# A change to a kernel

A Trainium2 kernel in Tile for eight cores. Each change is traced through the code before it is run; then its result is given, and at the end why.

## The inputs

From the reference program:

~~~python
D_MODEL = 1024
BATCH = 1
SEQ = 1024
DEPTH = 1
N_META = 16
HEAD_DIM = 64
CONV_WIDTH = D_MODEL // 4
CONV_HEADS = CONV_WIDTH // HEAD_DIM
CONV_K = 3
POOL_WIDTH = D_MODEL // 4
POOL_WINDOWS = (2, 4, 8, 16)
N_POOL_GROUPS = len(POOL_WINDOWS)
PG = POOL_WIDTH // N_POOL_GROUPS
ATTN_WIDTH = D_MODEL // 2
ATTN_HEADS = ATTN_WIDTH // HEAD_DIM
MIX_WIDTH = CONV_WIDTH + POOL_WIDTH + ATTN_WIDTH
IN_WIDTH = 3 * CONV_WIDTH + POOL_WIDTH + 3 * ATTN_WIDTH
D_FF = 4 * D_MODEL
Q_BLOCK = 128
EPS = 1e-6
SPLITS = (CONV_WIDTH, 2 * CONV_WIDTH, 3 * CONV_WIDTH,
          3 * CONV_WIDTH + POOL_WIDTH,
          3 * CONV_WIDTH + POOL_WIDTH + ATTN_WIDTH,
          3 * CONV_WIDTH + POOL_WIDTH + 2 * ATTN_WIDTH)
kernel_name = "hybrid_conv_pool_stickbreak_trunk"
_drawn_inputs = setup_float32
def setup_float32(seed: int = 0) -> dict:
    key = jax.random.key(0)
    ks = jax.random.split(key, 12)
    f32 = jnp.float32
    nrm = lambda k, s: jax.random.normal(k, s, f32)
    return {
        "x": nrm(ks[0], (BATCH, SEQ, D_MODEL)),
        "meta_tokens": nrm(ks[1], (N_META, D_MODEL)),
        "g_mix": 1.0 + 0.02 * nrm(ks[2], (DEPTH, D_MODEL)),
        "w_in": nrm(ks[3], (DEPTH, D_MODEL, IN_WIDTH)) * D_MODEL ** -0.5,
        "w_conv": nrm(ks[4], (DEPTH, CONV_K, CONV_WIDTH)) * CONV_K ** -0.5,
        "w_pool": nrm(ks[5], (DEPTH, N_POOL_GROUPS, PG, PG)) * PG ** -0.5,
        "pool_scale": 1.0 + 0.02 * nrm(ks[6], (DEPTH, POOL_WIDTH)),
        "w_out": nrm(ks[7], (DEPTH, MIX_WIDTH, D_MODEL)) * MIX_WIDTH ** -0.5,
        "g_mlp": 1.0 + 0.02 * nrm(ks[8], (DEPTH, D_MODEL)),
        "w_up": nrm(ks[9], (DEPTH, D_MODEL, D_FF)) * D_MODEL ** -0.5,
        "w_down": nrm(ks[10], (DEPTH, D_FF, D_MODEL)) * D_FF ** -0.5,
        "g_final": 1.0 + 0.02 * nrm(ks[11], (D_MODEL,)),
    }
def setup_float32(seed=0):
    import zlib
    import numpy as np
    out = dict(_drawn_inputs(seed))
    spreads = {}
    factors = {'meta_tokens': 2.744,
     'g_mix': 2.988,
     'pool_scale': 31.506,
     'g_mlp': 13.403,
     'g_final': 7.973}
    for name, (base, spread) in spreads.items():
        noise = np.random.default_rng([zlib.crc32(name.encode()), seed]).standard_normal(out[name].shape)
        drawn = base * np.exp(spread * noise) if base else spread * noise
        out[name] = __import__('jax').numpy.asarray(drawn.astype(out[name].dtype))
    for name, factor in factors.items():
        out[name] = (out[name] * factor).astype(out[name].dtype)
    return out
def setup_inputs():
    return {k: jnp.asarray(v).astype(jnp.bfloat16) for k, v in setup_float32(0).items()}
~~~

## The kernel

This version passes the check below.

~~~python
from contextlib import ExitStack
import numpy as np
import concourse.bass as bass
from concourse import mybir
from concourse.libnrt import PhysicalAddress, logical_to_physical_core_id
from concourse.masks import make_identity
from concourse.replica_groups import get_dma_mask_from_physical
F32 = mybir.dt.float32
BF = mybir.dt.bfloat16
AF = mybir.ActivationFunctionType
ALU = mybir.AluOpType
ET = mybir.EngineType
EPS = 1e-6
GROUP = [list(range(8))]
def input_shard_spec():
    return {
        "w_up": (None, None, "hbm"),
        "w_down": (None, None, "hbm"),
        "w_out": (None, None, "hbm"),
        "g_mlp": (None, "hbm"),
        "pool_scale": (None, "hbm"),
        "w_conv": (None, None, "hbm"),
        "w_pool": (None, "hbm", None, None),
        "g_final": ("hbm",),
    }
def target(arm, rank):
    logical = arm.logical - arm.logical % 8 + rank
    phys = logical_to_physical_core_id(logical, arm.node_id_4)
    mask = get_dma_mask_from_physical(arm.pa.phys, phys)
    return PhysicalAddress.from_phys(phys, node_id=arm.node_id_4), mask
def pieces_of(m):
    n = -(-(16 + 128 * m) // 512)
    base, extra = divmod(m, n)
    sizes = [base + (1 if j >= n - extra else 0) for j in range(n)]
    cuts, at = [], 0
    for s in sizes:
        cuts.append((at, at + s))
        at += s
    return cuts
def kernel(tc, ins, outs):
    nc = tc.nc
    x, meta, w_in = ins["x"], ins["meta_tokens"], ins["w_in"]
    w_up, w_down, w_out = ins["w_up"], ins["w_down"], ins["w_out"]
    out = outs[0]
    V, S, G, T, Y = nc.vector, nc.scalar, nc.gpsimd, nc.tensor, nc.sync
    pid = Y.partition_id()
    par = Y.snap(pid % 2)
    opar = Y.snap(1 - par)
    pair = Y.snap(pid // 2)
    pid_v = V.partition_id()
    xcol = V.snap((pid_v % 2) * 512)
    pid_g = G.partition_id()
    win_g = G.snap((pid_g // 2) * 1024)
    pid_s = S.partition_id()
    win_s = S.snap((pid_s // 2) * 1024)
    coef = np.zeros((2, 128, 4), np.float32)
    for p in range(2):
        for half in range(2):
            w = (2, 4, 8, 16)[2 * p + half]
            coef[p, 64 * half : 64 * half + 64] = (w >= 4, w >= 8, w >= 16, 1.0 / w)
    coef_d = nc.inline_tensor(coef.reshape(256, 4))
    es = ExitStack()
    sb = es.enter_context(tc.sbuf_pool(name="sb", bufs=1))
    ring2 = es.enter_context(tc.sbuf_pool(name="ring2", bufs=2))
    ring3 = es.enter_context(tc.sbuf_pool(name="ring3", bufs=3))
    xpool = es.enter_context(tc.sbuf_pool(name="xp", bufs=5))
    xT = sb.tile([128, 9, 8, 128], BF, name="xT")
    yr = [sb.tile([128, 8, 64], BF, name=f"yr{t}") for t in range(2)]
    ycp_o = sb.tile([128, 2, 2, 128], BF, name="ycp_o")
    hT_o = [sb.tile([128, 4, 128], BF, name=f"hT_o{t}") for t in range(2)]
    hs_o = sb.tile([128, 2], F32, name="hs_o")
    mT_o = [[sb.tile([128, 8, 128], BF, name=f"mT_o{t}{i}") for i in range(2)] for t in range(2)]
    og = [
        sb.tile([128, 8, n + 1], mybir.dt.int32, name=f"og{i}") for i, n in enumerate((256, 128, 80, 48))
    ]
    with es, tc.collective(
        replica_groups=GROUP,
        shared_outs=[
            xT[:, 5:9], yr[0][:], yr[1][:], ycp_o[:], hT_o[0][:], hT_o[1][:], hs_o[:],
            *[m[:] for mt in mT_o for m in mt], *[o[:] for o in og],
        ],
        sems=15,
    ) as cc, tc.manual_schedule():
        S_X, S_A2A, S_YCP, S_H, S_HS, S_M, S_G = 0, 1, 3, 4, 6, 7, 11
        def pair_send(dst, src, sem):
            for arm in tc.SwitchCoreId([ET.Pool]):
                pa, mask = target(arm, (arm.logical % 8) ^ 1)
                cc.remote_dma(
                    dst, src, remote_sem=cc.sems[sem], pid=pa.pnc, routing_id=pa.rid, dma_engine_mask=mask
                )
                cc.wait_inc(cc.sems[sem], bin(mask).count("1"), acquire=[dst])
        recent = []
        def load(dst, src, paced=True):
            i = Y.dma_start(out=dst, in_=src)
            if paced and len(recent) >= 3:
                tc.add_manual_dep(
                    i.ins, recent[-3].ins.name,
                    mybir.DependencyInfo(mybir.DependencyClass.Sync, mybir.DependencyReason.DATA),
                    reason="pace",
                )
            recent.append(i)
            return i
        warm = sb.tile([1, 1], F32, name="warm")
        V.memset(warm[:], 0.0)
        xts = []
        def load_x(i):
            t_ = xpool.tile([128, 1024], BF, name="xt")
            load(t_[:], x[0, 128 * i : 128 * i + 128, :], False)
            xts.append(t_)
        load_x(0)
        S.activation(warm[:], warm[:], AF.Sigmoid)
        pg = sb.tile([8, 128], BF, name="pg")
        xm = sb.tile([16, 1024], BF, name="xm")
        S.dma_start(out=pg[:], in_=ins["g_mix"][0].rearrange("(a b) -> a b", b=128))
        S.dma_start(out=xm[:], in_=meta[:, :])
        ident = sb.tile([128, 128], BF, name="ident")
        make_identity(nc, ident[:])
        wblk = sb.tile([128, 128], BF, name="wblk")
        V.memset(wblk[:], 0.0)
        xo = sb.tile([128, 2, 512], BF, name="xo")
        xq = x[0].rearrange("(t q p) d -> q p t d", t=2, p=128)
        own = xpool.tile([128, 1024], BF, name="xt")
        load(own[:], xq[bass.ds(pair, 1), :, 1, :].rearrange("o p d -> (o p) d"), False)
        load_x(1)
        w_ina = w_in[0].rearrange("(a p) n -> p a n", p=128)
        wqkv = sb.tile([128, 8, 192], BF, name="wqkv")
        def load_w(c):
            load(wqkv[:, :, 64 * c : 64 * c + 64], w_ina[:, :, bass.ds(pid * 64 + (1024 + 512 * c), 64)], False)
        load_w(1)
        load_x(2)
        load_w(0)
        load_x(3)
        load_w(2)
        prow = sb.tile([8, 128], BF, name="prow")
        cf = sb.tile([128, 4], F32, name="cf")
        load(prow[5:8, :], ins["w_conv"][0], False)
        load(prow[4:5, :], ins["pool_scale"][:, :], False)
        load(cf[:], coef_d[:][bass.ds(par * 128, 128), :], False)
        for g in range(2):
            load(wblk[64 * g : 64 * g + 64, 64 * g : 64 * g + 64], ins["w_pool"][0, g], False)
        load(prow[0:4, :], ins["g_mlp"][0].rearrange("(a b) -> a b", b=128), False)
        wcp = [ring2.tile([128, 4, 512], BF, name="wcp") for _ in range(2)]
        for c in (2, 1, 0, 3):
            for h in range(2):
                load(
                    wcp[h][:, :, 128 * c : 128 * c + 128],
                    w_ina[:, 4 * h : 4 * h + 4, bass.ds(par * 128 + 256 * c, 128)],
                )
        load(xo[:], xq[bass.ds(pair, 1), :, :, bass.ds(par * 512, 512)].rearrange("o p t d -> (o p) t d"))
        wo = sb.tile([128, 8, 512], BF, name="wo")
        wor = w_out[0]
        for k, row in enumerate((par * 128, par * 128 + 256, opar * 128, opar * 128 + 256)):
            load(wo[:, k, :], wor[bass.ds(row, 128), :])
        for h in range(2):
            load(
                wo[:, 4 + 2 * h : 6 + 2 * h, :],
                wor[512 + 256 * h : 768 + 256 * h, :].rearrange("(a p) n -> p a n", p=128),
            )
        gf = sb.tile([128, 512], BF, name="gf")
        load(gf[:], ins["g_final"][0:512].partition_broadcast(128))
        wu = [sb.tile([128, 8, 512], BF, name=f"wu{i}") for i in range(4)]
        w_upa = w_up[0].rearrange("(a p) n -> p a n", p=128)
        for i in range(4):
            for half, p_ in ((0, par), (1, opar)):
                for q in range(2):
                    load(
                        wu[i][:, 4 * half + 2 * q : 4 * half + 2 * q + 2, :],
                        w_upa[:, bass.ds(p_ * 4 + 2 * q, 2), 512 * i : 512 * i + 512],
                    )
        w_dna = w_down[0].rearrange("(a p) n -> p a n", p=128)
        wd = []
        def load_wd(i, tile_):
            p_ = par if i < 4 else opar
            for q in range(2):
                load(
                    tile_[:, 1024 * q : 1024 * q + 1024].rearrange("p (a n) -> p a n", a=2),
                    w_dna[:, bass.ds(p_ * 16 + (4 * (i % 4) + 2 * q), 2), :],
                )
            wd.append(tile_)
        for i in range(4):
            load_wd(i, sb.tile([128, 2048], BF, name=f"wd{i}"))
        mask = sb.tile([128, 512], BF, name="mask")
        G.memset(mask[:], 0.0)
        G.affine_select(
            out=mask[:, 384:512], in_=mask[:, 384:512], pattern=[[-1, 128]], compare_op=ALU.is_gt, fill=1.0, base=0,
            channel_multiplier=1,
        )
        eps = sb.tile([128, 1], F32, name="eps")
        G.memset(eps[:], EPS)
        mhalf = sb.tile([128, 8], F32, name="mhalf")
        G.memset(mhalf[:], -0.5)
        VV = sb.tile([128, 9, 64], BF, name="VV")
        G.memset(VV[:, 0, :], 0.0)
        NB = 3
        aa = [sb.tile([128, 9 * 128], BF, name=f"aa{i}") for i in range(NB)]
        for a_ in aa:
            G.memset(a_[:, 16:128], 0.0)
        mm = es.enter_context(tc.psum_pool(name="mm", bufs=3))
        pt = es.enter_context(tc.psum_pool(name="pt", bufs=2))
        pz = es.enter_context(tc.psum_pool(name="pz", bufs=2))
        pv = es.enter_context(tc.psum_pool(name="pv", bufs=1))
        ss = sb.tile([128, 6], F32, name="ss")
        rs = sb.tile([128, 6], F32, name="rs")
        srcs = [xm, *xts, own]
        junks = []
        def stat(i):
            n = 16 if i == 0 else 128
            junk = sb.tile([128, 1024], BF, name="junk") if not junks else junks[0]
            junks.append(junk)
            S.activation(junk[0:n, :], srcs[i][0:n, :], AF.Square, accum_out=ss[0:n, i : i + 1])
        def rstd(i):
            n = 16 if i == 0 else 128
            G.tensor_scalar(rs[0:n, i : i + 1], ss[0:n, i : i + 1], 1.0 / 1024, EPS, ALU.mult, ALU.add)
            G.tensor_tensor(rs[0:n, i : i + 1], rs[0:n, i : i + 1], mhalf[0:n, 0:1], ALU.pow)
        xgs = sb.tile([128, 4, 128], BF, name="xgs")
        gm = sb.tile([128, 8], F32, name="gm")
        pc = sb.tile([128, 8], F32, name="pc")
        def params(dst, src):
            pc_p = pt.tile([128, 8], BF, name="tp")
            T.transpose(pc_p[:], src[:], ident[0:8, 0:8])
            V.tensor_copy(dst[:], pc_p[:])
        xns = {}
        tps = {}
        def scaled(i):
            n = 16 if i == 0 else 128
            xn = ring2.tile([128, 1024], BF, name="xn")
            if i == 5:
                V.tensor_scalar(xn[:, 0:512], own[:, bass.ds(xcol, 512)], rs[:, 5:6], None, ALU.mult)
            else:
                V.tensor_scalar(xn[0:n, :], srcs[i][0:n, :], rs[0:n, i : i + 1], None, ALU.mult)
            xns[i] = xn
        def transposed(i):
            n = 16 if i == 0 else 128
            tp = pt.tile([128, 8, 128], BF, name="tp")
            for k in range(4 if i == 5 else 8):
                T.transpose(tp[:, k, 0:n], xns[i][0:n, 128 * k : 128 * k + 128], ident[0:n, 0:n])
            tps[i] = tp
        def gained(i):
            n = 16 if i == 0 else 128
            if i == 5:
                V.tensor_copy(xgs[:], tps[i][:, 0:4, :])
            elif i in (2, 3):
                S.copy(xT[:, i, :, :], tps[i][:])
            else:
                V.tensor_copy(xT[:, i, :, 128 - n : 128], tps[i][:, :, 0:n])
        def scale_w(c0, c1):
            w_ = wqkv[:, :, c0:c1]
            V.tensor_tensor(w_, w_, gm[:].unsqueeze(2).broadcast_to([128, 8, c1 - c0]), ALU.mult)
        def scale_xw():
            for k in range(8):
                V.tensor_scalar(xw[:, k, 1], xw[:, k, 1], gm[:, k : k + 1], None, ALU.mult)
        def send_x():
            inc = cc.remote_dma_broadcast_einops(
                xT[:, 5:9].rearrange("p j (h k) t -> p (j h) (k t)", h=2), xgs[:].rearrange("p k t -> p (k t)"),
                remote_sem=cc.sems[S_X], repeat="R p f -> S p R f",
            )
            cc.wait_inc(cc.sems[S_X], inc, acquire=[xT[:, 5:9]])
        QT = sb.tile([64, 1024], BF, name="QT")
        KT = sb.tile([64, 1040], BF, name="KT")
        def project_meta():
            kp = mm.tile([128, 512], F32, name="mm")
            for k in range(8):
                T.matmul(
                    kp[0:64, 0:16], lhsT=wqkv[:, k, 64:128], rhs=xT[:, 0, k, 112:128],
                    start=(k == 0), stop=(k == 7),
                )
            for k in range(8):
                T.matmul(
                    kp[0:16, 64:128], lhsT=xT[:, 0, k, 112:128], rhs=wqkv[:, k, 128:192],
                    start=(k == 0), stop=(k == 7),
                )
            S.copy(KT[:, 0:16], kp[0:64, 0:16])
            S.copy(VV[0:16, 0, :], kp[0:16, 64:128])
        def project_qk(t0, nt):
            n = 128 * nt
            qk = mm.tile([128, 512], F32, name="mm")
            for k in range(8):
                T.matmul(
                    qk[:, 0:n].rearrange("p (t n) -> p t n", t=nt), lhsT=wqkv[:, k, 0:128],
                    rhs=xT[:, 1 + t0 : 1 + t0 + nt, k, :], start=(k == 0), stop=(k == 7),
                )
            S.copy(QT[:, 128 * t0 : 128 * t0 + n], qk[0:64, 0:n])
            V.tensor_copy(KT[:, 16 + 128 * t0 : 16 + 128 * t0 + n], qk[64:128, 0:n])
        def project_v(t0, nt):
            vp = mm.tile([128, 512], F32, name="mm")
            for t in range(nt):
                for k in range(8):
                    T.matmul(
                        vp[:, 64 * t : 64 * t + 64], lhsT=xT[:, 1 + t0 + t, k, :], rhs=wqkv[:, k, 128:192],
                        start=(k == 0), stop=(k == 7),
                    )
            S.copy(VV[:, 1 + t0 : 1 + t0 + nt, :].rearrange("p a b -> p (a b)"), vp[:, 0 : 64 * nt])
        ysrc = [sb.tile([128, 8, 64], BF, name=f"ysrc{t}") for t in range(2)]
        blocks = {}
        pieces = []
        for i in range(8):
            for b0, b1 in reversed(pieces_of(i + 1)):
                pieces.append((i, b0, b1))
        def stage_a(s):
            i, b0, b1 = pieces[s]
            diag = b1 == i + 1
            k0 = 0 if b0 == 0 else 16 + 128 * b0
            k1 = 16 + 128 * b1
            n = k1 - k0
            if diag:
                P_ = ring2.tile([128, 1041], F32, name="P")
                blocks[i] = P_
                V.memset(P_[:, k1 : k1 + 1], 1.0)
            P_ = blocks[i]
            a_ = aa[i % NB]
            z = pz.tile([128, 512], F32, name="z")
            T.matmul(z[:, 0:n], lhsT=QT[:, 128 * i : 128 * i + 128], rhs=KT[:, k0:k1], start=True, stop=True)
            p_ = ring2.tile([128, 512], F32, name="p")
            S.activation(p_[:, 0:n], z[:, 0:n], AF.Sigmoid, scale=-0.125)
            V.tensor_tensor_scan(
                P_[:, k0:k1][:, ::-1], p_[:, 0:n][:, ::-1], (mask[:, 512 - n : 512] if diag else p_[:, 0:n])[:, ::-1],
                1.0 if diag else P_[:, k1 : k1 + 1], ALU.mult, ALU.max if diag else ALU.bypass,
            )
            if b0 == 0:
                G.tensor_tensor(a_[:, 0:16], P_[:, 1:17], P_[:, 0:16], ALU.subtract)
            kk = 16 + 128 * b0
            G.tensor_tensor(
                a_[:, 128 + 128 * b0 : 128 + 128 * b1], P_[:, kk + 1 : k1 + 1], P_[:, kk:k1], ALU.subtract
            )
        aTs = {}
        yvs = {}
        def stage_b(s):
            i, b0, b1 = pieces[s]
            lo = 0 if b0 == 0 else b0 + 1
            nb = b1 + 1 - lo
            tp = pt.tile([128, 8, 128], BF, name="tp")
            for b in range(nb):
                T.transpose(tp[:, b, :], aa[i % NB][:, 128 * (lo + b) : 128 * (lo + b) + 128], ident[:])
            aT = ring3.tile([128, 5, 128], BF, name="aT")
            if s > 10:
                V.tensor_copy(aT[:, 0:nb, :], tp[:, 0:nb, :])
            else:
                S.copy(aT[:, 0:nb, :], tp[:, 0:nb, :])
            aTs[s] = aT
        def stage_c(s):
            i, b0, b1 = pieces[s]
            lo = 0 if b0 == 0 else b0 + 1
            nb = b1 + 1 - lo
            diag = b1 == i + 1
            if diag:
                yvs[i] = pv.tile([128, 64], F32, name="av")
            for b in reversed(range(nb)):
                T.matmul(
                    yvs[i][:], lhsT=aTs[s][:, b, :], rhs=VV[:, lo + b, :], start=(diag and b == nb - 1),
                    stop=(lo + b == 0),
                )
            if lo == 0:
                s0 = 2 * (i % 4)
                S.copy(ysrc[i // 4][:, s0 : s0 + 2, :], yvs[i][:].unsqueeze(1).broadcast_to([128, 2, 64]))
        def send_y(t):
            inc = cc.remote_dma_broadcast_einops(
                yr[t][:], ysrc[t][:], remote_sem=cc.sems[S_A2A + t], rearrange="R p S f -> S p R f"
            )
            cc.wait_inc(cc.sems[S_A2A + t], inc, acquire=[yr[t][:]])
        dg = sb.tile([128, 3, 128], BF, name="dg")
        ycp = sb.tile([128, 2, 2, 128], BF, name="ycp")
        cx = sb.tile([128, 2, 130], F32, name="cx")
        cs = sb.tile([128, 2, 130], BF, name="cs")
        cb = sb.tile([128, 2, 128], F32, name="cb")
        pin = sb.tile([128, 2, 144], F32, name="pin")
        xf = xT[:].rearrange("p j k t -> p (j k t)")
        def conv_weights():
            for j in range(3):
                G.tensor_scalar(dg[:, j, :], ident[:], pc[:, 5 + j : 6 + j], 1.0, ALU.mult, ALU.mult)
        xw = sb.tile([128, 8, 2, 144], BF, name="xw")
        def window(t):
            for first, n, at in ((0, 16, 112), (1, 128, 0)):
                base = 1024 * (4 * t + first)
                if t == 0:
                    src = xf[:, bass.ds(win_g + base, 1024)].rearrange("p (k n) -> p k n", k=8)[:, :, at : at + n]
                    gb = gm[:].unsqueeze(2).broadcast_to([128, 8, n])
                    G.tensor_tensor(xw[:, :, t, 16 * first : 16 * first + n], src, gb, ALU.mult)
                else:
                    src = xf[:, bass.ds(win_s + base, 1024)].rearrange("p (k n) -> p k n", k=8)[:, :, at : at + n]
                    S.copy(xw[:, :, t, 16 * first : 16 * first + n], src)
        def cproj(c, halo):
            n = 128 + halo
            ps_ = mm.tile([128, 512], F32, name="mm")
            pst = ps_[:, 0 : 2 * n].rearrange("p (t n) -> p t n", t=2)
            for k in range(8):
                T.matmul(
                    pst, lhsT=wcp[k // 4][:, k % 4, 128 * c : 128 * c + 128], rhs=xw[:, k, :, 16 - halo : 144],
                    start=(k == 0), stop=(k == 7),
                )
            return pst
        def conv_a():
            S.copy(cx[:], cproj(2, 2))
        def conv_b():
            V.tensor_mul(cs[:], cproj(1, 2), cx[:])
        def conv_c():
            S.copy(cb[:], cproj(0, 0))
        def conv_d():
            S.copy(pin[:], cproj(3, 16))
        wsum = [sb.tile([128, 2, 144], F32, name=f"wsum{w}") for w in (2, 4, 8, 16)]
        pooled = sb.tile([128, 2, 128], BF, name="pooled")
        def window_sums(steps):
            for i in steps:
                src, w = wsum[i - 1], 1 << i
                if i == 0:
                    V.tensor_tensor(wsum[0][:, :, 1:144], pin[:, :, 1:144], pin[:, :, 0:143], ALU.add)
                elif i < 4:
                    V.scalar_tensor_tensor(
                        wsum[i][:, :, 2 * w - 1 : 144], src[:, :, w - 1 : 144 - w], cf[:, i - 1 : i],
                        src[:, :, 2 * w - 1 : 144], ALU.mult, ALU.add,
                    )
                else:
                    V.scalar_tensor_tensor(
                        pooled[:], src[:, :, 16:144], cf[:, 3:4], pin[:, :, 16:144], ALU.mult, ALU.subtract
                    )
        def conv_e():
            cvp = mm.tile([128, 512], F32, name="mm")
            cv = cvp[:, 0:256].rearrange("p (t n) -> p t n", t=2)
            for j in range(3):
                T.matmul(cv, lhsT=dg[:, j, :], rhs=cs[:, :, j : j + 128], start=(j == 0), stop=(j == 2))
            V.tensor_mul(ycp[:, 0, :, :], cv, cb[:])
        def conv_f():
            plp = mm.tile([128, 512], F32, name="mm")
            pl = plp[:, 0:256].rearrange("p (t n) -> p t n", t=2)
            T.matmul(pl, lhsT=wblk[:], rhs=pooled[:], start=True, stop=True)
            V.tensor_scalar(ycp[:, 1, :, :], pl, pc[:, 4:5], None, ALU.mult)
        h32 = sb.tile([128, 2, 512], F32, name="h32")
        hs = sb.tile([128, 2], F32, name="hs")
        hTm = [sb.tile([128, 4, 128], BF, name=f"hTm{t}") for t in range(2)]
        hps = {}
        def h_cp(t, ks):
            if t not in hps:
                hps[t] = mm.tile([128, 512], F32, name="mm")
            for k in ks:
                src = ycp if k < 2 else ycp_o
                T.matmul(hps[t][:], lhsT=src[:, k % 2, t, :], rhs=wo[:, k, :], start=(k == 0), stop=(t == 0 and k == 3))
        yTs = {}
        def y_transpose(t):
            tp = pt.tile([128, 8, 128], BF, name="tp")
            for c in range(4):
                T.transpose(tp[:, c, :], yr[t][:, 2 * c : 2 * c + 2, :].rearrange("p a b -> p (a b)"), ident[:])
            yT = ring2.tile([128, 512], BF, name="hb")
            (S.copy if t == 0 else V.tensor_copy)(yT[:], tp[:, 0:4, :].rearrange("p a b -> p (a b)"))
            yTs[t] = yT
        hbs = {}
        def h_attn(t):
            for c in range(4):
                T.matmul(
                    hps[t][:], lhsT=yTs[t][:, 128 * c : 128 * c + 128], rhs=wo[:, 4 + c, :], start=False,
                    stop=(t == 1 and c == 3),
                )
        def h_out(t):
            hp = hps[t]
            hb = ring2.tile([128, 512], BF, name="hb")
            V.tensor_add(hb[:], hp[:], xo[:, t, :])
            V.tensor_add(h32[:, t, :], hp[:], xo[:, t, :])
            hbs[t] = hb
        def h_transpose(t):
            if t == 0:
                tp = pz.tile([128, 512], F32, name="z")[:].bitcast(BF).rearrange("p (k n) -> p k n", k=8)
            else:
                tp = pt.tile([128, 8, 128], BF, name="tp")
            for k in range(4):
                T.transpose(tp[:, k, :], hbs[t][:, 128 * k : 128 * k + 128], ident[:])
            for k in range(4):
                V.tensor_scalar(hTm[t][:, k, :], tp[:, k, :], pc[:, k : k + 1], None, ALU.mult)
            pair_send(hT_o[t][:], hTm[t][:], S_H + t)
        def h_stat(t):
            junk = ring2.tile([128, 512], BF, name="hb")
            S.activation(junk[:], h32[:, t, :], AF.Square, accum_out=hs[:, t : t + 1])
        mT = [[sb.tile([128, 8, 128], BF, name=f"mT{t}{i}") for i in range(2)] for t in range(2)]
        ups = {}
        def mlp_up(t, g, half, js=(0, 1)):
            if (t, g) not in ups:
                pool, name = (pz, "z") if g else (mm, "mm")
                ups[t, g] = [pool.tile([128, 512], F32, name=name) for _ in range(2)]
            for j in js:
                for kk in range(4 * half, 4 * half + 4):
                    src = hTm[t] if half == 0 else hT_o[t]
                    for f in range(4):
                        T.matmul(
                            ups[t, g][j][:, 128 * f : 128 * f + 128],
                            lhsT=wu[2 * g + j][:, kk, 128 * f : 128 * f + 128], rhs=src[:, kk % 4, :],
                            start=(kk == 0 and f == 0), stop=(kk == 7), skip_group_check=True,
                        )
        def up_out(t, g):
            for j in range(2):
                rl = ring2.tile([128, 512], F32, name="p")
                S.activation(rl[:], ups[t, g][j][:], AF.Relu)
                V.tensor_mul(
                    mT[t][g][:, 4 * j : 4 * j + 4, :].rearrange("p a b -> p (a b)"), rl[:], rl[:]
                )
            pair_send(mT_o[t][g][:], mT[t][g][:], S_M + 2 * t + g)
        r2 = sb.tile([128, 2], F32, name="r2")
        dps = {}
        def mlp_down(i, ks, t, c0, n):
            if i not in dps:
                dps[i] = mm.tile([128, 512], F32, name="mm")
            for k in ks:
                src = mT[t][k // 8] if k < 16 else mT_o[t][(k - 16) // 8]
                at = 512 * (k % 4) + c0
                T.matmul(
                    dps[i][:, 0:n], lhsT=src[:, k % 8, :], rhs=wd[k // 4][:, at : at + n],
                    start=(k == 0), stop=(k == 31),
                )
        def send_out(i, t, c0, n):
            h2 = ring2.tile([128, 512], F32, name="p")
            V.scalar_tensor_tensor(
                h2[:, 0:n], dps[i][:, 0:n], r2[:, t : t + 1], h32[:, t, c0 : c0 + n], ALU.mult, ALU.add
            )
            og_s = sb.tile([128, n // 2 + 1], mybir.dt.int32, name=f"og_s{i}")
            junk = ring2.tile([128, 512], BF, name="hb")
            m = n // 2
            S.activation(junk[:, 0:n], h2[:, 0:n], AF.Square, accum_out=og_s[:, m : m + 1].bitcast(F32))
            V.tensor_mul(og_s[:, 0:m].bitcast(BF), h2[:, 0:n], gf[:, c0 : c0 + n])
            inc = cc.remote_dma_broadcast_einops(
                og[i][:], og_s[:, 0 : m + 1], remote_sem=cc.sems[S_G + i], repeat="R p f -> S p R f"
            )
            cc.wait_inc(cc.sems[S_G + i], inc, acquire=[og[i][:]])
        def finish(t, parts):
            st = sb.tile([128, 4], F32, name=f"st{t}")
            sp = sb.tile([128, 4, 2, len(parts)], F32, name=f"sp{t}")
            for j, (i, c0, n) in enumerate(parts):
                V.tensor_copy(
                    sp[:, :, :, j], og[i][:, :, n // 2].rearrange("p (a b) -> p a b", b=2).bitcast(F32)
                )
            V.tensor_reduce(st[:], sp[:].rearrange("p a b c -> p a (b c)"), mybir.AxisListType.X, ALU.add)
            S.activation(st[:], st[:], AF.Sqrt, bias=eps[:], scale=1.0 / 1024)
            V.reciprocal(st[:], st[:])
            for q in range(4):
                fin = xpool.tile([128, 1024], BF, name="xt")
                for i, c0, n in parts:
                    src = og[i][:, 2 * q : 2 * q + 2, 0 : n // 2].bitcast(BF)
                    dst = fin[:].rearrange("p (a b) -> p a b", a=2)[:, :, c0 : c0 + n]
                    if q == 3 or q == 0 and i == 2:
                        S.activation(dst, src, AF.Copy, scale=st[:, q : q + 1])
                    else:
                        V.tensor_scalar(dst, src, st[:, q : q + 1], None, ALU.mult)
                Y.dma_start(out=out[0, 512 * t + 128 * q : 512 * t + 128 * q + 128, :], in_=fin[:])
        scratch = pv.tile([128, 64], F32, name="av")
        def keep_warm(n):
            for _ in range(n):
                T.matmul(scratch[:], lhsT=ident[:], rhs=ident[:, 0:64], start=True, stop=True)
        for i in (1, 5, 0, 2, 3, 4):
            stat(i)
        for i in (1, 5, 0, 2):
            rstd(i)
        params(gm, pg)
        keep_warm(42)
        scaled(1)
        transposed(1)
        keep_warm(9)
        scaled(5)
        gained(1)
        scaled(0)
        transposed(5)
        keep_warm(13)
        gained(5)
        send_x()
        rstd(3)
        rstd(4)
        scale_w(0, 128)
        transposed(0)
        keep_warm(18)
        scaled(2)
        gained(0)
        project_qk(0, 1)
        transposed(2)
        keep_warm(7)
        gained(2)
        scaled(3)
        transposed(3)
        gained(3)
        scaled(4)
        scale_w(128, 192)
        transposed(4)
        project_qk(1, 1)
        gained(4)
        window(0)
        project_meta()
        project_v(0, 2)
        project_qk(2, 2)
        stage_a(0)
        stage_a(1)
        window(1)
        project_v(2, 2)
        stage_a(2)
        project_qk(4, 4)
        params(pc, prow)
        for s in range(14):
            if s == 6:
                send_y(0)
            if s + 3 < 14:
                stage_a(s + 3)
            if s == 0:
                scale_xw()
                conv_weights()
            if s == 1:
                project_v(4, 4)
            if s == 2:
                conv_d()
            if s == 3:
                window_sums((0, 1))
                conv_a()
            if s == 4:
                window_sums((2, 3))
                conv_b()
            if s == 5:
                window_sums((4,))
                conv_c()
            if s == 6:
                conv_e()
                conv_f()
            if s == 7:
                pair_send(ycp_o[:], ycp[:], S_YCP)
            if s == 8:
                h_cp(0, range(2))
            if s == 9:
                h_cp(1, range(2))
                h_attn(0)
                h_cp(0, range(2, 4))
                h_out(0)
            if s == 10:
                h_cp(1, range(2, 4))
                for i in (4, 5):
                    load_wd(i, ring2.tile([128, 1041], F32, name="P")[:].bitcast(BF))
                for i in (6, 7):
                    load_wd(i, ring2.tile([128, 4, 512], BF, name="wcp")[:].rearrange("p a n -> p (a n)"))
            stage_b(s)
            if s > 11:
                mlp_up(0, 0, 0, (s - 12,))
            if s:
                stage_c(s - 1)
            if s == 8:
                y_transpose(0)
            if s == 10:
                h_transpose(0)
        stage_c(13)
        send_y(1)
        h_stat(0)
        S.activation(warm[:], warm[:], AF.Sqrt)
        mlp_up(0, 0, 1)
        y_transpose(1)
        up_out(0, 0)
        mlp_up(0, 1, 0)
        h_attn(1)
        h_out(1)
        mlp_up(0, 1, 1, (0,))
        h_transpose(1)
        mlp_up(0, 1, 1, (1,))
        h_stat(1)
        up_out(0, 1)
        pair_send(hs_o[:], hs[:], S_HS)
        mlp_down(0, range(32), 0, 0, 512)
        V.tensor_add(r2[:], hs[:], hs_o[:])
        V.tensor_scalar(r2[:], r2[:], 1.0 / 1024, EPS, ALU.mult, ALU.add)
        V.reciprocal(r2[:], r2[:])
        mlp_up(1, 0, 0)
        send_out(0, 0, 0, 512)
        mlp_up(1, 0, 1)
        up_out(1, 0)
        mlp_up(1, 1, 0)
        mlp_up(1, 1, 1)
        finish(0, [(0, 0, 512)])
        up_out(1, 1)
        last = [(1, 0, 256), (2, 256, 160), (3, 416, 96)]
        (_, c1, n1), (_, c2, n2), (_, c3, n3) = last
        mlp_down(1, range(24), 1, c1, n1)
        mlp_down(2, range(24), 1, c2, n2)
        mlp_down(1, range(24, 32), 1, c1, n1)
        send_out(1, 1, c1, n1)
        mlp_down(2, range(24, 32), 1, c2, n2)
        send_out(2, 1, c2, n2)
        mlp_down(3, range(32), 1, c3, n3)
        send_out(3, 1, c3, n3)
        finish(1, last)
~~~

## The check

Each version is built for the chip and then run in the instruction-level simulator with its race detector on. The run must end, and the outputs must be finite and agree with the reference within bounds. A version can fail by a data race, a semaphore race, a deadlock, NaN or inf, wrong values, a read of memory that it has not written, or a refusal by the build. The simulator fills memory that was never written with NaN and refuses most reads of bytes that still belong to an earlier tile. Tile gives a tile its slot at its first write; tiles of one tag take their slots in the order in which the code first writes them, while other ready work may be reordered; a deadlock over slots is found when the kernel is built.

## Change 1, to the kernel above

~~~diff
--- before.py
+++ after.py
@@ -255,8 +255,8 @@
                 remote_sem=cc.sems[S_X], repeat="R p f -> S p R f",
             )
             cc.wait_inc(cc.sems[S_X], inc, acquire=[xT[:, 5:9]])
-        QT = sb.tile([64, 1024], BF, name="QT")
-        KT = sb.tile([64, 1040], BF, name="KT")
+        QT = sb.tile([128, 1024], BF, name="QT")
+        KT = sb.tile([128, 1040], BF, name="KT")
         def project_meta():
             kp = mm.tile([128, 512], F32, name="mm")
             for k in range(8):
@@ -269,7 +269,7 @@
                     kp[0:16, 64:128], lhsT=xT[:, 0, k, 112:128], rhs=wqkv[:, k, 128:192],
                     start=(k == 0), stop=(k == 7),
                 )
-            S.copy(KT[:, 0:16], kp[0:64, 0:16])
+            S.copy(KT[0:64, 0:16], kp[0:64, 0:16])
             S.copy(VV[0:16, 0, :], kp[0:16, 64:128])
         def project_qk(t0, nt):
             n = 128 * nt
@@ -279,8 +279,10 @@
                     qk[:, 0:n].rearrange("p (t n) -> p t n", t=nt), lhsT=wqkv[:, k, 0:128],
                     rhs=xT[:, 1 + t0 : 1 + t0 + nt, k, :], start=(k == 0), stop=(k == 7),
                 )
-            S.copy(QT[:, 128 * t0 : 128 * t0 + n], qk[0:64, 0:n])
-            V.tensor_copy(KT[:, 16 + 128 * t0 : 16 + 128 * t0 + n], qk[64:128, 0:n])
+            S.copy(QT[0:64, 128 * t0 : 128 * t0 + n], qk[0:64, 0:n])
+            if t0 == 4:
+                S.copy(QT[64:128, 512:1024], qk[0:64, 0:n])
+            V.tensor_copy(KT[0:64, 16 + 128 * t0 : 16 + 128 * t0 + n], qk[64:128, 0:n])
         def project_v(t0, nt):
             vp = mm.tile([128, 512], F32, name="mm")
             for t in range(nt):
@@ -296,8 +298,23 @@
         for i in range(8):
             for b0, b1 in reversed(pieces_of(i + 1)):
                 pieces.append((i, b0, b1))
+        zs = {}
+        beside = {5: 6, 7: 8, 9: 10, 12: 13}
+        def scores(s, row=0):
+            i, b0, b1 = pieces[s]
+            k0 = 0 if b0 == 0 else 16 + 128 * b0
+            k1 = 16 + 128 * b1
+            zs[s] = pz.tile([128, 512], F32, name="z")
+            T.matmul(
+                zs[s][:, 0 : k1 - k0], lhsT=QT[row : row + 64, 128 * i : 128 * i + 128],
+                rhs=KT[row : row + 64, k0:k1], start=True, stop=True,
+            )
         def stage_a(s):
             i, b0, b1 = pieces[s]
+            if s not in zs:
+                scores(s)
+                if s in beside:
+                    scores(beside[s], 64)
             diag = b1 == i + 1
             k0 = 0 if b0 == 0 else 16 + 128 * b0
             k1 = 16 + 128 * b1
@@ -308,8 +325,7 @@
                 V.memset(P_[:, k1 : k1 + 1], 1.0)
             P_ = blocks[i]
             a_ = aa[i % NB]
-            z = pz.tile([128, 512], F32, name="z")
-            T.matmul(z[:, 0:n], lhsT=QT[:, 128 * i : 128 * i + 128], rhs=KT[:, k0:k1], start=True, stop=True)
+            z = zs[s]
             p_ = ring2.tile([128, 512], F32, name="p")
             S.activation(p_[:, 0:n], z[:, 0:n], AF.Sigmoid, scale=-0.125)
             V.tensor_tensor_scan(
@@ -581,6 +597,7 @@
         project_qk(2, 2)
         stage_a(0)
         stage_a(1)
+        G.tensor_copy(KT[64:128, 0:400], KT[0:64, 0:400])
         window(1)
         project_v(2, 2)
         stage_a(2)
@@ -589,6 +606,8 @@
         for s in range(14):
             if s == 6:
                 send_y(0)
+            if s == 7:
+                conv_f()
             if s + 3 < 14:
                 stage_a(s + 3)
             if s == 0:
@@ -609,8 +628,6 @@
                 conv_c()
             if s == 6:
                 conv_e()
-                conv_f()
-            if s == 7:
                 pair_send(ycp_o[:], ycp[:], S_YCP)
             if s == 8:
                 h_cp(0, range(2))
~~~

### Trace

1. The hunks in order, without judgement.
 - `QT`, `KT` grow from 64 to 128 partitions; the per-partition bytes stay at 2048 and 2080.
 - `project_meta` writes `KT[0:64, 0:16]`.
 - `project_qk` writes `QT[0:64]` and `KT[0:64]`; for `t0 == 4` a second `S.copy` writes `QT[64:128, 512:1024]`.
 - New `zs`, `beside`, `scores(s, row)`: the score matmul goes into a pz tile of tag "z" (bufs=2), optionally from rows 64 to 127.
 - `stage_a` calls `scores(s)` if needed, plus `scores(beside[s], 64)`, and takes `z = zs[s]`.
 - `G.tensor_copy(KT[64:128, 0:400], KT[0:64, 0:400])` after `stage_a(1)`.
 - `conv_f()` now runs under `if s == 7:` ahead of `stage_a(s + 3)`.
 - The lines `conv_f()` and `if s == 7:` after `conv_e()` go away, so `pair_send(ycp_o[:], ycp[:], S_YCP)` falls under another condition.

2. Space for the taller tiles. SBUF reserves a tile's bytes on all 128 partitions, and neither free size changes. Growth is zero; closed.

3. The pieces, by hand from `pieces_of`. m=1: (0,1). m=2: (0,2). m=3: (0,3). m=4: 528 columns, two pieces, (0,2),(2,4). m=5: (0,2),(2,5). m=6: (0,3),(3,6). m=7: (0,3),(3,7). m=8: 1040 columns, three pieces, (0,2),(2,5),(5,8). Reversed within each block:
 s0 (0,0,1), s1 (1,0,2), s2 (2,0,3), s3 (3,2,4), s4 (3,0,2), s5 (4,2,5), s6 (4,0,2), s7 (5,3,6), s8 (5,0,3), s9 (6,3,7), s10 (6,0,3), s11 (7,5,8), s12 (7,2,5), s13 (7,0,2).
 This makes 14 pieces, in agreement with `range(14)`.

4. Does every upper-row matmul read written bytes? The partners are s6, s8, s10, s13, with b0=0. Their keys are columns 0:272, 0:400, 0:400, 0:272, all inside the copied 0:400. The copy's source: 0:16 from `project_meta`, 16:144 from `project_qk(0, 1)`, 144:272 from `project_qk(1, 1)`, 272:528 from `project_qk(2, 2)`. All four precede the `G.tensor_copy` in the code. The queries are blocks i=4,5,6,7, columns 512 to 1023, which `QT[64:128, 512:1024]` covers; `project_qk(4, 4)` precedes the loop, and `stage_a(5)` is called at s=2. No hole here.

5. Operand legality. The Pool copy has SBUF on both sides and bf16 on both, and no PSUM. It shifts 64 partitions from start 0 to start 64; the Trainium skill does not forbid that, although its GPSIMD page describes each core as working on its own 16 partitions. A small doubt remains. The Scalar copy reads PSUM partitions 0 to 63 and writes SBUF 64 to 127, a shift of the same kind as the printed `V.tensor_copy(KT[0:64, ...], qk[64:128, ...])`. Both operands of the row-64 matmul start at partition 64, so they agree on the row tile.

6. Do row tiles 0 and 64 collide in PSUM? The Trainium skill's PSUM page says that two row tiles may not write one bank at the same time. `zs[s]` and `zs[beside[s]]` are two live tiles of tag "z", each 512 fp32 = one 2 KiB bank. Both are live until their sigmoids, so they sit in distinct banks. Closed.

7. Can the two pz slots deadlock? First writes run z3, z4, z5, z6 and so on.
 - `stage_a(5)`: z5 needs z3 released, by sigmoid(3); z6 needs z4, by sigmoid(4). Both sigmoids precede in code.
 - `stage_a(6)` allocates nothing.
 - `stage_a(7)`: z7 after z5, z8 after z6; sigmoid(6) lies in `stage_a(6)`, earlier.
 - `stage_a(9)`: z9 after z7, z10 after z8.
 - `stage_a(11)`: z11 after z9. `stage_a(12)`: z12 after z10, z13 after z11.
 - `h_transpose(0)` at s=10 needs z12, whose sigmoid lies in `stage_a(12)` at s=9. `mlp_up(0, 1, 0)` comes later and needs z13, read in `stage_a(13)` at s=10, and the transpose tile.
 Every wait points to an earlier instruction; no cycle.

8. Sizes: s9 has 4 blocks, 512 columns with k0=400, which fills the bank exactly; s8 has n=400. Both fit.

9. Now the moved convolution lines. After the change the loop body reads:
 `if s == 7: conv_f()` ahead of `stage_a`, and lower down
 `if s == 6: conv_e()` followed at the same indentation by `pair_send(ycp_o[:], ycp[:], S_YCP)`.
 The removed `if s == 7:` was what guarded the send. Which trip sends, and which trip writes?
 - s=6: `conv_e` ends in `V.tensor_mul(ycp[:, 0, :, :], cv, cb[:])`, which writes only index 0. Then `pair_send` reads `ycp[:]`, the whole [128, 2, 2, 128].
 - s=7: `conv_f` ends in `V.tensor_scalar(ycp[:, 1, :, :], pl, ...)`, which writes index 1, one trip after the send.

10. Could anything else have written `ycp[:, 1]` before s=6? `ycp` is `sb.tile([128, 2, 2, 128], BF, name="ycp")` from a bufs=1 pool, and its uses are `conv_e`, `conv_f`, `pair_send` and the read in `h_cp`. No memset touches it and the kernel runs a single layer, so no previous trip filled it. At the send, 256 bf16 columns on each of 128 partitions have no writer.

11. Could the tracker move the send after `conv_f`? Dependencies follow the traced order: the send is a read recorded before the s=7 write, so that later write becomes write-after-read and must wait for the send. Reordering cannot repair this; the ordering forces the early read on every schedule. A data race is therefore not the natural form of this fault.

12. What follows downstream: the peer's `ycp_o[:, 1]` receives the fill. `h_cp(0, range(2, 4))` at s=9 uses k=3, that is `ycp_o[:, 1, t, :]`, as lhsT, accumulating into `hps[0]`. With NaN fill, h would be NaN in every row, and the outputs with it. If the source read itself is refused or reported, the failure appears at the s=6 send, ahead of any NaN result.

13. The semaphore side: the number of increments on `cc.sems[S_YCP]` and the arming of the wait are unchanged; only their place moved one trip earlier. `conv_f` at s=7 takes one mm buffer, whose predecessors are read earlier, and `pooled` is complete at s=5 through `window_sums((4,))`. Nothing further fails there.

14. Weighing. The score pairing holds: its bytes are written, its banks are distinct and its slots release in order. The certain fault is the send at s=6 of a half-written `ycp`, met on every schedule and every core. The forecast is a read of never-written memory, the second half of `ycp`; NaN reaching h is the alternative form in which the same fault could be reported, and the Pool partition shift is a remote chance of a build refusal.

Verdict before the run: it reads memory that it has not written, or goes out of bounds (chance of passing: 3 in 100).

### Result

The version read memory that it had not written, or went out of bounds.

~~~text
concourse.bass_interp.WorkerFailure: Worker process crashed during simulation: 1 (exit code 1), 2 (exit code 1), 3 (exit code 1), 4 (exit code 1), 5 (exit code 1), 6 (exit code 1), 7 (exit code 1), 8 (exit code 1)
Worker 1 raised RuntimeError: Attempt to read data for sbuf tensor ycp_263 (id: 64) accessed memory that's partially uninitialized
(The other workers' errors are in this exception's `raised`, and on stderr.)
~~~

## Trying a fix

Steps 9 and 10 of the trace found this: the partially uninitialized tensor `ycp_263` in Worker 1's message is `ycp`, read by the send at s=6 before `conv_f` writes index 1 at s=7. Restoring the removed guard before `pair_send` repairs the order and keeps the moved `conv_f()`.

~~~diff
--- before.py
+++ after.py
@@ -629,4 +629,5 @@
             if s == 6:
                 conv_e()
+            if s == 7:
                 pair_send(ycp_o[:], ycp[:], S_YCP)
             if s == 8:
~~~

`conv_e` fills index 0 at s=6, `conv_f` fills index 1 at the head of s=7, and the send follows both in that trip. The first reader of `ycp_o` is still at s=9. No tile, semaphore or byte is added. What remains is a fault the crash hid in the paired scores: the Pool copy across partitions or the two pz slots. Their written bytes, banks and releases all check out, so the risk is small. Chance of passing: 90 in 100.

The patched version passed the check.

The run confirms that with the guard back nothing else in the change fails the check; the patched version was not run on a chip. The patch cures the fault and gives up nothing: `conv_f()` stays ahead of `stage_a(s + 3)`, the score pairs stay, and the send returns to its trip in the kernel before the change. By the code, placing the send directly after `conv_f()` in the earlier `if s == 7:` would also order it after both writes (not run).

## Why change 1 failed

The rule is the check's: memory must be written before it is read. Before the change, `conv_e()` and `conv_f()` both stood under s=6 and the send under s=7, so code order alone protected it.

The result on a chip would be wrong as well: by the code, the peer would receive stale bytes in `ycp_o[:, 1]`, and `h_cp(0, range(2, 4))` and `h_cp(1, range(2, 4))` multiply them into h (not run).

The trace in hindsight. The forecast was right. Steps 9 to 11 decided it: the send at s=6, the write of `ycp[:, 1]` at s=7, and a dependency that forces the early read. Recounted, the pieces of step 3, the 256 unwritten columns of step 10 and the slot order of step 7 hold.

Step 5's doubt about the Pool partition shift is settled for the check only, since the patched version keeps that copy.

To carry over. When a diff moves a call out from under a condition, read which statements remain beneath each condition, and check that every byte that a send reads is written, in code order, before the send.
